# A change to a kernel

A Trainium2 kernel in Tile. Each change is traced through the code before it is run; then its result is given, and at the end why.

## The inputs

From the reference program:

~~~python
D_MODEL = 1024
BATCH = 1
SEQ = 512
DEPTH = 1
MIX_WIDTH = D_MODEL
MLSTM_WIDTH = D_MODEL // 2
MLSTM_HEADS = 4
MLSTM_HEAD_DIM = MLSTM_WIDTH // MLSTM_HEADS
CHUNK = 64
CONV_WIDTH = 4
POOL_WIDTH = MIX_WIDTH - MLSTM_WIDTH
POOL_WINDOWS = (2, 4, 8, 16)
POOL_GROUP = POOL_WIDTH // len(POOL_WINDOWS)
N_IN = 4 * MLSTM_WIDTH + 2 * MLSTM_HEADS + POOL_WIDTH
MEM_LEN = 256
XATTN_HEADS = 4
XATTN_HEAD_DIM = D_MODEL // XATTN_HEADS
N_EXPERTS = 16
N_GROUPS = 4
EXPERTS_PER_GROUP = N_EXPERTS // N_GROUPS
TOP_K = 2
D_EXPERT = D_MODEL // 4
MOE_BLOCK = 128
DEEPNORM_ALPHA = (2 * DEPTH) ** 0.25
DEEPNORM_BETA = (8 * DEPTH) ** -0.25
LN_EPS = 1e-5
GRID_W = 64
CTX_LEN = 256
N_MIXERS = 3
HY_ORDER = 2
HY_FILTER_WIDTH = 64
HY_EMB_DIM = 33
HY_INNER_MLPS = 2
HY_DECAY_TARGET = 1e-2
HY_SHORT_DECAY_PCT = 0.3
HY_LONG_DECAY_PCT = 1.5
RW_HEAD_DIM = 64
RW_HEADS = D_MODEL // RW_HEAD_DIM
RW_DECAY_LORA = max(32, int(round(1.8 * D_MODEL ** 0.5 / 32)) * 32)
RW_GN_EPS = 64e-5
def setup_inputs(seed=0):
    out = dict(first_inputs(seed))
    for name, value in second_inputs(seed + 1).items():
        if name != "x":
            out[name + "_2"] = value
    return out
def setup_inputs(seed=0):
    import zlib
    import numpy as np
    out = dict(_drawn_inputs(seed))
    spreads = {}
    factors = {'b_i': 64.0,
     'head_norm_g': 4.231,
     'router_bias': 2.877,
     'ln_moe_b': 2.857,
     'hy_b_in_2': 3.639,
     'hy_conv_b_2': 3.456,
     'hy_f_b1_2': 2.795,
     'hy_f_freq_2': 8.0,
     'hy_b_out_2': 3.732,
     'pool_scale': 3.311}
    for name, (base, spread) in spreads.items():
        noise = np.random.default_rng([zlib.crc32(name.encode()), seed]).standard_normal(out[name].shape)
        drawn = base * np.exp(spread * noise) if base else spread * noise
        out[name] = __import__('jax').numpy.asarray(drawn.astype(out[name].dtype))
    for name, factor in factors.items():
        out[name] = (out[name] * factor).astype(out[name].dtype)
    return out
~~~

## The kernel

This version passes the check below. Parts that the changes do not touch are left out, as marked.

~~~python
import math
from contextlib import contextmanager, nullcontext
import numpy as np
import concourse.bass as bass
import concourse.tile as tile
from concourse import mybir
F32 = mybir.dt.float32
F32R = mybir.dt.float32r
BF16 = mybir.dt.bfloat16
I32 = mybir.dt.int32
AF = mybir.ActivationFunctionType
ALU = mybir.AluOpType
AX = mybir.AxisListType
PSUM = bass.MemoryType.PSUM
DRAM = bass.MemoryType.DRAM
P = 128
S = 512
D = 1024
E = 16
NS = 64
CAP = 128
ALPHA = 2.0 ** 0.25
A1 = ()
DN = 4
TE = 13
A2 = (0,)
PERM = np.concatenate([np.arange(256), np.arange(511, 255, -1)])
def _cols(w, n=P):
    k, m = w.shape
    return w.reshape(k // P, P, m // n, n).transpose(2, 1, 0, 3)
def _rows(w, kk=2, n=512):
    k, m = w.shape
    return w.reshape(k // P // kk, kk, P, m // n, n).transpose(3, 0, 2, 1, 4).reshape(-1, P, kk, n)
def _pc(v):
    return v.reshape(-1, P).T
def _pad_cols(w, n):
    k, m = w.shape
    z = np.zeros((P, k // P, n), np.float32)
    z[:, :, :m] = w.reshape(k // P, P, m).transpose(1, 0, 2)
    return z
def _constants():
    c = {}
    c["ident"] = np.eye(P)
    c["tri"] = np.triu(np.ones((P, P)), 1)
    sg = np.zeros((P, 2, 4))
    sr = np.zeros((P, 16))
    for g in range(4):
        for h in range(4):
            sg[32 * g + h, 0, h] = 1
            sg[32 * g + 4 + h, 1, h] = 1
        for e in range(E):
            sr[32 * g + e, e] = 1
    c["sg"], c["sr"] = sg, sr
    sh = np.zeros((4, 4, P))
    for h in range(4):
        sh[h, h] = 1
    c["sh"] = sh
    pinv = np.zeros((P, 4, 16))
    for g, w in enumerate((2, 4, 8, 16)):
        pinv[:, g] = 1.0 / np.minimum(np.arange(1, 17), w)
    c["pinv"] = pinv
    rows, gw = S // 64, 64
    r = np.repeat(np.arange(rows), gw).astype(np.float64)
    q = np.tile(np.arange(gw), rows).astype(np.float64)
    om = 1.0 / (10000.0 ** (np.arange(256) / 256.0))
    place = np.concatenate([r == i for i in range(rows)] + [q == i for i in range(gw)] + [r >= 0]).reshape(-1, S)
    c["place"] = place[:, PERM].reshape(-1, 4, P)
    table = np.zeros((rows + gw, D))
    for n, m, o in ((rows, 0, 0), (gw, rows, 512)):
        a = np.arange(n)[:, None] * om
        table[m:m + n, o:o + 512] = np.concatenate([np.sin(a), np.cos(a)], 1)
    c["table"] = table
    j = np.arange(1, 257)
    tt = np.concatenate([j, 512 - j])
    tt[511] = 0
    f = np.linspace(1e-4, 15, 16).astype(np.float32).astype(np.float64)
    ang = f[None] * (2.0 * math.pi * tt / S)[:, None]
    c["feat"] = np.concatenate([(tt / (S - 1.0))[:, None], np.cos(ang), -np.sin(ang)], 1).T
    dl = np.abs(np.linspace(math.log(1e-2) / 1.5, math.log(1e-2) / 0.3, D))
    win = np.exp(-(tt / (S - 1.0))[:, None] * dl[None])
    win[511] = 0.0
    c["win"] = win.reshape(4, P, 2, 512).transpose(2, 1, 0, 3)
    fc = np.concatenate([np.arange(0, 512, 2), np.arange(1, 512, 2)]).astype(np.float64)
    fs = fc.copy()
# ... lines 85 to 108 left out
    eb[:, 2] = np.tile([4.0, 3.0, 2.0, 1.0], 4)
# ... lines 110 to 112 left out
def layout(i):
# ... lines 114 to 143 left out
    o["modb"] = g["mod_b_2"]
    o["wh"] = _cols(g["hy_w_in_2"][0])
    o["hbc"] = np.stack([_pc(g["hy_b_in_2"][0]), _pc(g["hy_conv_b_2"][0])]
                        + [_pc(g["hy_conv_w_2"][0, t]) for t in range(3)], 2)
    o["fw1"] = g["hy_f_w1_2"][0]
    o["fbq"] = np.stack([g["hy_f_b1_2"][0], g["hy_f_b2_2"][0, 0], g["hy_f_b2_2"][0, 1],
                         g["hy_f_freq_2"][0]], 1)
    o["fw2"] = g["hy_f_w2_2"][0].transpose(1, 0, 2)
    f3 = g["hy_f_w3_2"][0].reshape(64, 2, 2048)
    o["fw3"] = np.concatenate([f3, f3], 0)
    o["fbias"] = g["hy_f_bias_2"][0].reshape(1, 2048)
    o["who"] = _rows(g["hy_w_out_2"][0])
    o["rw2"] = _pad_cols(g["moe_router_2"][0], 32)
    w1 = g["moe_w1_2"][0].reshape(E, 8, P, 4, 512).transpose(0, 3, 2, 1, 4)
    w3 = g["moe_w3_2"][0].reshape(E, 8, P, 4, 512).transpose(0, 3, 2, 1, 4)
    o["w13"] = np.stack([w1[:, 0], w1[:, 1], w3[:, 0], w3[:, 1], w1[:, 2], w1[:, 3], w3[:, 2], w3[:, 3]], 1)
    o["w2"] = g["moe_w2_2"][0].reshape(E, 4, 4, P, D).transpose(0, 1, 3, 2, 4)
    return {k: np.ascontiguousarray(v, dtype=np.float32) for k, v in o.items()}
class Sp:
    def __init__(self, h, l):
        self.h, self.l = h, l
    def __getitem__(self, i):
        return Sp(self.h[i], self.l[i])
class Halves:
    def __init__(self, parts):
        self.parts = parts
    def __getitem__(self, i):
        return self.parts[i[1] // 4][(i[0], i[1] % 4) + tuple(i[2:])]
class Builder:
    def __init__(self, tc, T, out, dbg=None, upto=99):
        self.tc, self.nc, self.T, self.out = tc, tc.nc, T, out
        self.dbg, self.upto = dbg or {}, upto
        self.nev = 0
    def dump(self, name, ap):
        if name in self.dbg:
            self.nc.gpsimd.dma_start(self.dbg[name], ap)
    def cst(self, name, shape=None, src=None, eng=None):
        src = self.T[name] if src is None else src
        t = self.C.tile(list(src.shape) if shape is None else shape, F32, name="c_" + name, tag="c_" + name)
        (eng or self.nc.sync).dma_start(t, src)
        return t
    def mm(self, ps, a, b, first=True, last=True, skip=False):
        te = self.nc.tensor
        if isinstance(a, Sp):
            te.matmul(ps, a.h, b.h, start=first, stop=False, skip_group_check=skip)
            te.matmul(ps, a.h, b.l, start=False, stop=False, skip_group_check=skip)
            self.lastmm = te.matmul(ps, a.l, b.h, start=False, stop=last, skip_group_check=skip)
        else:
            te.matmul(ps, a, b, start=first, stop=last, skip_group_check=skip)
    def split(self, f, d, lo_eng=None, hi_eng=None):
        nc = self.nc
        if hi_eng is None:
            nc.scalar.activation(d.h, f, AF.Copy)
        else:
            hi_eng.tensor_copy(d.h, f)
        (lo_eng or nc.gpsimd).tensor_tensor(d.l, f, d.h.bitcast(F32), op=ALU.subtract)
        return d
    def evac_split(self, ps, d):
        self.evac = self.nc.scalar.activation(d.h, ps, AF.Copy)
        self.nc.vector.tensor_tensor(d.l, ps, d.h.bitcast(F32), op=ALU.subtract)
    def stage(self, src, eng=None):
        n = int(np.prod(src.shape[1:]))
        f = self.W.tile([P, 1024], F32, name="w", tag="w", bufs=self.nw)[:, :n]
        (eng or self.nc.sync).dma_start(f.rearrange("p (a b) -> p a b", b=src.shape[2]), src)
        return f
    def load_w(self, src, lo_eng=None, hi_eng=None, extra=None, eng=None, staged=None):
        f = self.stage(src, eng) if staged is None else staged
        n = f.shape[1]
        if extra is not None:
            t = extra
        else:
            self.nld += 1
            p = self.V if self.V and self.nld % 2 else self.W
            t = p.tile([P, 2, 1024], F32R, name="wh", tag="wh", bufs=3)
        r = lambda q: q[:, :n].rearrange("p (a b) -> p a b", b=src.shape[2])
        self.split(f, Sp(t[:, 0, :n], t[:, 1, :n]), lo_eng, hi_eng)
        return Sp(r(t[:, 0]), r(t[:, 1]))
    def load_f(self, src):
        return self.stage(src).rearrange("p (a b) -> p a b", b=src.shape[2])
    def psum(self, shape=None, name="ps"):
        return self.PS.tile(shape or [P, 512], F32, name=name, tag="ps", bufs=2)
    def psumt(self, name="pt"):
        return self.PS.tile([P, 512], F32, name=name, tag="pt", bufs=2)
    def psum2(self, name="pb"):
        return self.PS.tile([P, 2, 512], F32, name=name, tag="pb", bufs=2)
    def big(self, shape, dt=F32, name="A"):
        t = self.A.tile([P, 4128], dt, name=name, tag="A", bufs=self.na)
        n = int(np.prod(shape[1:]))
        v = t[:, :n]
        if len(shape) == 3:
            v = v.rearrange("p (a b) -> p a b", b=shape[2])
        elif len(shape) == 4:
            v = v.rearrange("p (a b c) -> p a b c", b=shape[2], c=shape[3])
        return v
    def bigsp(self, shape, name):
        return Sp(self.big(shape, F32R, name + "h"), self.big(shape, F32R, name + "l"))
    def wide(self, n=1024, name="wide"):
        return self.K.tile([P, 1024], F32, name=name, tag="row", bufs=self.nrow)[:, :n]
    def small(self, shape, name, dt=F32, bufs=4):
        return self.K.tile(shape, dt, name=name, tag=name, bufs=bufs)
    def work(self, n=512, dt=F32, name="wk"):
        t = self.K.tile([P, 520], dt, name=name, tag="wk", bufs=self.nwk)
        return t[:, :n]
    def rowbc(self, src_row, n=1024, eng=None):
        t = self.wide(n, "row")
        (eng or self.nc.sync).dma_start(t, src_row.to_broadcast([P, n]))
        return t
    def rsqrt(self, v, n, tag):
        y = self.small([P, n], tag + "y")
        self.lastpow = self.nc.gpsimd.tensor_tensor(y, v, self.mhalf[:, :n], op=ALU.pow)
        return y
    def ln_stats(self, r, eps):
        vec = self.nc.vector
        st = self.small([P, 2, 6], "lst")
        for h in range(2):
            vec.bn_stats(st[:, h], r[h] if isinstance(r, list) else r[:, h * 512:(h + 1) * 512])
        mv = self.small([P, 2], "lmv")
        vec.bn_aggr(mv, st.rearrange("p a b -> p (a b)"))
        ve = self.small([P, 1], "lve")
        vec.tensor_scalar(ve, mv[:, 1:2], eps, None, op0=ALU.add)
        return mv[:, 0:1], self.rsqrt(ve, 1, "l")
    def ln_stats_act(self, r, eps, junk):
        act, vec = self.nc.scalar, self.nc.vector
        s = self.small([P, 4], "lsa", bufs=2)
        act.activation(junk, r, AF.Copy, accum_out=s[:, 0:1])
        vec.tensor_scalar(s[:, 1:2], s[:, 0:1], 1.0 / D, None, op0=ALU.mult)
        vec.tensor_scalar(s[:, 2:3], s[:, 0:1], -1.0 / D, None, op0=ALU.mult)
        act.activation(junk, r, AF.Square, bias=s[:, 2:3], accum_out=s[:, 3:4])
        ve = self.small([P, 1], "lve")
        vec.tensor_scalar(ve, s[:, 3:4], 1.0 / D, eps, op0=ALU.mult, op1=ALU.add)
        return s[:, 1:2], self.rsqrt(ve, 1, "l")
    def ln_affine(self, r, eps, g, b, out=None, junk=None):
        vec = self.nc.vector
        mu, rs = self.ln_stats(r, eps) if junk is None else self.ln_stats_act(r, eps, junk)
        out = r if out is None else out
        vec.scalar_tensor_tensor(out, r, mu, g, op0=ALU.subtract, op1=ALU.mult)
        return vec.scalar_tensor_tensor(out, out, rs, b, op0=ALU.mult, op1=ALU.add)
    def ln_modulate(self, r, sc, sh, out, spread, sums=False):
        if not spread:
            return self.ln_affine(r, 1e-6, sc, sh, out=out, junk=out if sums else None)
        nc = self.nc
        mu, rs = self.ln_stats_act(r, 1e-6, out) if sums else self.ln_stats(r, 1e-6)
        nm = self.small([P, 1], "nmr")
        nc.vector.scalar_tensor_tensor(nm, mu, -1.0, rs, op0=ALU.mult, op1=ALU.mult)
        nc.scalar.activation(out, r, AF.Identity, bias=nm, scale=rs)
        nc.gpsimd.tensor_tensor(out, out, sc, op=ALU.mult)
        return nc.gpsimd.tensor_tensor(out, out, sh, op=ALU.add)
    def transpose_rows(self, src, j, d, scale=1.0):
        for h in range(2):
            ps = self.psumt()
            for k in range(4):
                c = (4 * h + k) * P
                self.turned = self.nc.tensor.transpose(ps[:, k * P:(k + 1) * P], src[:, c:c + P], self.ident)
            v = ps.rearrange("p (k t) -> p k t", t=P)
            t = slice(j * P, (j + 1) * P)
# ... lines 299 to 304 left out
    def phase(self, name):
        old = self.C
        with self.tc.tile_pool(name="ph" + name, bufs=1, side="right") as self.C:
            yield
        self.C = old
    def run(self):
        from contextlib import ExitStack
        tc, T = self.tc, self.T
        self.nw, self.nwh, self.na, self.nwk, self.nrow = 3, 6, 7, 5, 2
        with ExitStack() as st:
            self.C = st.enter_context(tc.tile_pool(name="C", bufs=1))
            self.K = st.enter_context(tc.tile_pool(name="K", bufs=2))
            self.A = st.enter_context(tc.tile_pool(name="A", bufs=1))
            self.PS = st.enter_context(tc.tile_pool(name="PS", bufs=2, space=PSUM))
            self.Z = st.enter_context(tc.tile_pool(name="Z", bufs=1))
            self.DR = st.enter_context(tc.tile_pool(name="DR", bufs=1, space=DRAM))
            self.setup()
            self.nw, self.nwf, self.V, self.nld = 3, 2, None, 0
            with ExitStack() as st:
                self.W = st.enter_context(tc.tile_pool(name="W", bufs=1))
                with self.phase("F"), tc.tile_pool(name="F", bufs=1) as self.F:
                    self.interleave((self.mixer(), 26), (self.filters(), 150))
                self.V = st.enter_context(tc.tile_pool(name="V", bufs=1))
# ... lines 328 to 355 left out
            if self.upto >= 6:
                with tc.tile_pool(name="W2", bufs=1, reuse_waits="tile") as self.W:
                    self.moe2(xr, hl, sv, af)
    def setup(self):
        nc = self.nc
        self.ident = self.cst("ident")
        self.ones = self.C.tile([P, P], F32, name="ones")
        nc.vector.memset(self.ones, 1.0)
        self.mhalf = self.C.tile([P, 4], F32, name="mhalf")
        nc.vector.memset(self.mhalf, -0.5)
        self.l1c = self.C.tile([P, 16], F32, name="l1c")
        self.hbc = self.cst("hbc")
        self.hw = self.C.tile([P, 24, 4], F32, name="hw")
    def interleave(self, *gens):
        live = [[g, 0.0, float(t)] for g, t in gens]
        while live:
            m = min(live, key=lambda q: q[1] / q[2])
            try:
                m[1] += next(m[0])
            except StopIteration:
                live.remove(m)
    def filters(self):
        nc, T = self.nc, self.T
        vec, act, pool, te = nc.vector, nc.scalar, nc.gpsimd, nc.tensor
        self.kd = self.DR.tile([2, 2, 4, P, 2, 512], F32, name="kd")
        self.kdb = self.DR.tile([2, 2, P, 512], F32, name="kdb")
# ... lines 382 to 409 left out
        ah = self.C.tile([P, 512], F32R, name="ah")
        act.activation(ah[:64], a, AF.Copy)
        vec.tensor_tensor(ah[64:], a, ah[:64].bitcast(F32), op=ALU.subtract)
        a0 = self.C.tile([64, 1], F32, name="a0")
        vec.tensor_copy(a0, a[:, 511:512])
        fkt = self.big([P, 2, 2, 1024], F32R, name="fk")
        for i in range(2):
            f = self.stage(T["fk"][:, 2 * i:2 * i + 2].rearrange("p f c k n -> p (f c) (k n)"))
            self.split(f, Sp(fkt[:, 0, i], fkt[:, 1, i]))
        v5 = lambda t: t.rearrange("p i (f c k n) -> p (i f) c k n", f=2, c=2, k=2)
        fk = Sp(v5(fkt[:, 0]), v5(fkt[:, 1]))
        kbt = self.C.tile([P, 2, 2, P], F32R, name="kb")
        kb = self.split(self.load_f(T["fkb"]), Sp(kbt[:, 0], kbt[:, 1]))
        yield 3
        fl = lambda t: t.rearrange("p a b -> p (a b)")
        for q in range(4):
            o, hf = q // 2, q % 2
            cols = slice(q * 512, (q + 1) * 512)
            bc = self.C.tile([P, 512], F32, name="bc")
            nc.sync.dma_start(bc, T["fbias"][:, cols].to_broadcast([P, 512]))
            h0 = self.C.tile([P, 512], F32, name="h0")
            for u in (1, 0):
# ... lines 432 to 440 left out
                wu = self.C.tile([P, 512], F32, name="wu", tag="fw", bufs=1)
                vec.tensor_tensor(wu, f3[:, 1], f3[:, 0], op=ALU.subtract if u else ALU.add)
                w3 = self.F.tile([P, 2, 512], F32R, name="w3", tag="w3", bufs=1)
# ... lines 444 to 460 left out
                yield 3
                if not u:
                    vec.tensor_tensor(sd[:, 0], sd[:, 0], sd[:, 1], op=ALU.max)
                    vec.tensor_tensor(sd[:, 0, 0:2], sd[:, 0, 0:2], sd[:, 0, 2:4], op=ALU.add)
# ... lines 465 to 494 left out
                if not u:
# ... lines 496 to 498 left out
                    ko = self.C.tile([P, 512], F32, name="kbo", tag="fw", bufs=1)
# ... lines 500 to 514 left out
    def ftile(self):
        return self.F.tile([P, 2, 512], F32, name="wf", tag="wf", bufs=self.nwf)
    def bigf(self, name):
        t = self.big([P, 2, 2048], F32R, name=name)
        v = lambda q: q.rearrange("p (a b c) -> p a b c", a=2, b=2)
        return Sp(v(t[:, 0]), v(t[:, 1]))
    def mixer(self):
        nc, T = self.nc, self.T
        vec, act, pool, te = nc.vector, nc.scalar, nc.gpsimd, nc.tensor
# ... lines 524 to 536 left out
        vec.tensor_scalar(hng, hng, 0.5, None, op0=ALU.mult)
# ... lines 538 to 543 left out
        mr = self.C.tile([4, 512], F32, name="mr")
        gc = self.C.tile([P, 4, 64], F32, name="gc")
        pv_ = {}
        def proj(src, name):
            w = self.load_w(src)
            p = self.psum(name=name)
            for k in range(8):
                self.mm(p, w[:, k], x[:, k], k == 0, k == 7)
            return p
# ... lines 553 to 577 left out
        def gates2(gn):
            p = self.psumt("pgt")
            for j in range(4):
                te.transpose(p[:, j * 64:(j + 1) * 64], gn[:, j * P:(j + 1) * P], self.ident[:64, :64])
            vec.tensor_copy(gc, p[:, :256].rearrange("p (j c) -> p j c", c=64))
        def proj_qk(u, h):
            p = proj(T["wqkvo"][4 * u + h], "pqk")
            z = self.work(520, name="z")
            vec.memset(z[:, 0:3], 0.0)
            act.activation(z[:, 3:515], p, AF.Copy)
            cw = conv[:, 4 * u + h]
            ac = self.work(name="ac")
            vec.tensor_scalar(ac, z[:, 0:512], cw[:, 0:1], None, op0=ALU.mult)
            for t in range(1, 4):
                vec.scalar_tensor_tensor(ac, z[:, t:t + 512], cw[:, t:t + 1], ac, op0=ALU.mult, op1=ALU.add)
            act.activation(qk[h % 2][u], ac, AF.Silu)
        def proj_v(h):
            p = proj(T["wqkvo"][8 + h], "pv")
            pv_[h] = self.work(name="vch")
            act.activation(pv_[h], p, AF.Copy)
        def proj_o(h):
            p = proj(T["wqkvo"][12 + h], "po")
            act.activation(sgt[h % 2], p, AF.Tanh, scale=0.5)
            vec.tensor_scalar(sgt[h % 2], sgt[h % 2], 1.0, hng[:, h:h + 1], op0=ALU.add, op1=ALU.mult)
        def head(h):
# ... lines 603 to 611 left out
            for i in range(4):
                n = S - i * P
                e = self.C.tile([P, n], F32, name=f"pp{i}", tag=f"pp{i}", bufs=1)
# ... lines 615 to 626 left out
            nv = self.C.tile([P, 4, 132], F32, name="nv", tag="nv", bufs=1)
# ... lines 628 to 660 left out
        def flip(m, p, s):
            for o, i in ((slice(0, 256), slice(0, 256)), (slice(256, 512), slice(511, 255, -1))):
                if len(s.shape) == 2 and s.shape[1] > 1:
                    vec.tensor_tensor(m[:, o], p[:, i], s[:, i], op=ALU.mult)
                else:
                    vec.tensor_scalar(m[:, o], p[:, i], s, None, op0=ALU.mult)
        def proj_u(g):
            p = proj(T["wu"][g], "pu")
            wnd = 2 << g
            u = self.work(name="u")
            act.activation(u, p, AF.Copy)
            s = u
            sp = 1
            while sp < wnd:
                s2 = self.work(name="s2")
                pool.tensor_tensor(s2[:, sp:], s[:, sp:], s[:, :S - sp], op=ALU.add)
                pool.tensor_copy(s2[:, :sp], s[:, :sp])
                s, sp = s2, 2 * sp
            pl = self.work(name="pl")
            vec.scalar_tensor_tensor(pl, s, 1.0 / wnd, u, op0=ALU.mult, op1=ALU.subtract)
            vec.tensor_tensor(s[:, :16], s[:, :16], pinv[:, g], op=ALU.mult)
            vec.tensor_tensor(pl[:, :16], s[:, :16], u[:, :16], op=ALU.subtract)
            pw = self.work(P, name="pw")
            nc.sync.dma_start(pw, T["pw"][:, g])
            return pw, pl
        def pool_out(g, pw, pl):
            p = self.psumt("ppm")
            self.mm(p, pw, pl)
            flip(mixed[:, 4 + g], p, psc[:, g:g + 1])
        def heads():
            for h in range(4):
                yield from head(h)
        hs, done = heads(), 0
        gn = gates()
        last = None
        for n in range(20):
            h, c = n // 4, n % 4
            if h < 4:
                (lambda: proj_v(h), lambda: proj_qk(0, h), lambda: proj_qk(1, h), lambda: proj_o(h))[c]()
            else:
                cur = (3 - c,) + proj_u(3 - c)
                if last:
                    pool_out(*last)
                last = cur
            yield 1
            if n == 1:
                gates2(gn)
            while done < 1.5 * (n + 1) - 4:
                next(hs, None)
                done += 1
                yield 0.2
        for _ in hs:
            yield 0.5
        pool_out(*last)
        self.dump("mixed", mixed)
    def mix_out(self, xr, x1):
        m, mixed = self.bigsp([P, 8, S], "mix"), self.mixed
        for j in range(4):
            t = slice(j * P, (j + 1) * P)
            self.split(mixed[:, :, t], m[:, :, t], (self.nc.vector, self.nc.gpsimd)[j % 2])
        self.proj_ln(m, self.T["wmix"], xr, 0, x1)
    def load_rows8(self, src, lo_eng=None):
        t = self.big([P, 2, 2, 1024], F32R, name="wx")
        return [[self.load_w(src[4 * n + k], lo_eng, extra=t[:, k] if n == 0 and k < 2 else None) for k in range(4)]
                for n in range(2)]
    def proj(self, a, w, j, name):
        pb = self.psum2(name)
        for n in range(2):
            for k in range(8):
                self.mm(pb[:, n], a[:, k, j * P:(j + 1) * P], w[n][k // 2][:, k % 2], k == 0, k == 7)
        return pb.rearrange("p a b -> p (a b)")
    def proj_ln(self, a, wsrc, xr, ln, d, xs=None):
        vec = self.nc.vector
        w = self.load_rows8(wsrc)
        if ln == 0:
            self.nc.sync.dma_start(xr, self.T["xr"])
        g = self.rowbc(self.T["lnr"][2 * ln:2 * ln + 1])
        b = self.rowbc(self.T["lnr"][2 * ln + 1:2 * ln + 2])
        for j in range(4):
            pb = self.proj(a, w, j, "pb")
            vec.scalar_tensor_tensor(xr[:, j], xr[:, j], ALPHA, pb, op0=ALU.mult, op1=ALU.add)
            self.last = self.ln_affine(xr[:, j], 1e-5, g, b)
            self.transpose_rows(xr[:, j], j, d)
            if xs is not None:
                self.split(xr[:, j], xs[:, j])
    def modulation(self):
        nc, T = self.nc, self.T
        vec, te = nc.vector, nc.tensor
        c = self.small([P, 8], "mc", bufs=1)
        nc.sync.dma_start(c, T["cT"])
        nc.scalar.activation(c, c, AF.Silu)
        self.md = self.DR.tile([6, 4, 256], F32, name="md")
        for i in range(6):
            acc = self.C.tile([P, D], F32, name="macc", tag="macc", bufs=1)
            for k in range(8):
                w = self.C.tile([P, D], F32, name="wm", tag="wm", bufs=2)
                nc.sync.dma_start(w, T["modw"][i, k])
                if k == 0:
                    vec.tensor_scalar(acc, w, c[:, :1], None, op0=ALU.mult)
                else:
                    vec.scalar_tensor_tensor(acc, w, c[:, k:k + 1], acc, op0=ALU.mult, op1=ALU.add)
                if k < 7:
                    yield
            b = self.wide(name="mb")[:1]
            nc.sync.dma_start(b, T["modb"][:, i * D:(i + 1) * D])
            p = self.psumt("pmd")[:, :256]
            for w, lhs in ((acc, self.ones[:, :32]), (b, self.ones[:1, :32])):
                for g in range(4):
                    te.matmul(p[32 * g:32 * g + 32], lhs, w[:, g * 256:(g + 1) * 256], start=w is acc, stop=w is b)
            r = self.work(256, name="ms")
            nc.scalar.activation(r, p, AF.Copy, bias=1.0 if i in (1, 2, 4, 5) else 0.0)
            for g in range(4):
                nc.sync.dma_start(self.md[i, g:g + 1], r[32 * g:32 * g + 1])
            yield
    def mdrow(self, i):
        return self.md[i].rearrange("g c -> (g c)")[None].to_broadcast([P, D])
    def modrow(self, i):
        return self.rowbc(self.mdrow(i))
    def attention(self, x):
        nc, T = self.nc, self.T
        vec, act, te = nc.vector, nc.scalar, nc.tensor
        mod = self.modulation()
        mt = self.big([P, 2, 2, 1024], F32R, name="mem")
        for i in range(2):
            f = self.stage(T["memT"][:, 4 * i:4 * i + 4])
            self.split(f, Sp(mt[:, 0, i], mt[:, 1, i]))
        r8 = lambda t: t.rearrange("p a (k m) -> p (a k) m", k=4)
        mem = Sp(r8(mt[:, 0]), r8(mt[:, 1]))
        kv = self.big([P, 2, 2048], name="kv")
        kT = kv[:, 0].rearrange("p (c m) -> p c m", m=256)
        vm = kv[:, 1].rearrange("p (j c) -> p j c", j=2)
        for ck in range(4):
            p = self.psum(name="pkm").rearrange("p (i m) -> p i m", i=2)
            for i in range(2):
                w = self.load_w(T["wk"][2 * ck + i])
                for k in range(8):
                    self.mm(p[:, i], w[:, k], mem[:, k], k == 0, k == 7)
# ... lines 798 to 801 left out
        for c in range(8):
            w = self.load_w(T["wq"][c])
            p = self.psum(name="pq")
            for k in range(8):
# ... lines 806 to 811 left out
        for it in range(8):
# ... lines 813 to 838 left out
            if it % 2:
                n, b = it // 4, (it // 2) % 2
                if b == 0:
                    wv = [self.load_w(T["wvv"][4 * n + kk]) for kk in range(4)]
                pv = self.psum(name="pvm")
                for k in range(8):
# ... lines 845 to 855 left out
    def moe1(self, xr, xT, xs):
        nc, T, tc = self.nc, self.T, self.tc
        vec, act, te, pool = nc.vector, nc.scalar, nc.tensor, nc.gpsimd
        sm = lambda sh, n, dt=F32: self.C.tile([P] + sh, dt, name=n)
        rw, sr, tri = self.cst("rw"), self.cst("sr"), self.cst("tri")
        gt4, eb, i128 = self.cst("gt4"), self.cst("eb"), self.cst("i128")
        rb = self.C.tile([P, 16], F32, name="rb")
# ... lines 863 to 867 left out
        self.yd = yd = self.DR.tile([E * CAP + 1, D], F32, name="yd")
# ... lines 869 to 882 left out
        vec.tensor_scalar(sc, sc, 1.0, None, op0=ALU.add)
# ... lines 884 to 901 left out
        vec.tensor_reduce(gx, gs, axis=AX.X, op=ALU.max)
        b4 = lambda a: a[:, :, None].to_broadcast([P, 4, 4])
        tt(gk, gs, b4(gx), op=ALU.is_equal)
        tt(gk, gk, eb[:, 2, :].rearrange("p (j g) -> p j g", g=4), op=ALU.mult)
        vec.tensor_reduce(gx, gk, axis=AX.X, op=ALU.max)
# ... lines 907 to 916 left out
        vec.tensor_reduce(cn, cm, axis=AX.X, op=ALU.add)
# ... lines 918 to 935 left out
        vec.tensor_reduce(gx, wt, axis=AX.X, op=ALU.add)
# ... lines 937 to 943 left out
        def rows_of(pr):
            oh = ohs[:, pr % 2].rearrange("p (j u c) -> p j u c", j=4, u=2)
            eq = tt(oh, i128[:, None, None, :].to_broadcast([P, 4, 2, CAP]),
                    sv[:, :, 2 * pr:2 * pr + 2, None].to_broadcast([P, 4, 2, CAP]), op=ALU.is_equal)
            return oh, self.big([P, 8, 2, 2 * CAP], F32R, name="xe"), pr, eq
        def gates(cur):
# ... lines 950 to 953 left out
            gr = self.C.tile([32, 256], F32, name="gr")
# ... lines 955 to 977 left out
        gather(cur, 0)
        gather(cur, 4)
        gt = gates(cur)
        ready = cur[3]
        for j in range(4):
            pool.tensor_scalar(xr[:, j], xr[:, j], ALPHA, None, op0=ALU.mult)
        over = sm([4, E], "over")
        ig = sm([2, 4], "ig", I32)
        def up(e, pair):
            xe = pair[1][:, :, :, (e % 2) * CAP:(e % 2 + 1) * CAP]
            w = []
            for i in range(4):
                with tc.issue_after(after[4 * e + i > 2].ins) if e < 2 else nullcontext():
                    w.append(self.load_w(T["wgu"][e, i], lo_eng=vec))
            p = self.psum(name="pgu")
            for k in range(8):
                self.mm(p, Sp(xe[:, k, 0], xe[:, k, 1]), w[k // 2][:, k % 2], k == 0, k == 7)
            hb = self.work(256, name="hb")
            act.activation(hb, p[:, :256], AF.Silu)
            tt(hb, hb, p[:, 256:], op=ALU.mult)
            return hb
        def turn(e, hb):
            pt = self.psum(name="pht2")
            for k in range(2):
                te.transpose(pt[:, k * P:(k + 1) * P], hb[:, k * P:(k + 1) * P], self.ident)
            ht = hts[:, e % 2].rearrange("p (a k s) -> p a k s", a=2, k=2)
            ht = Sp(ht[:, 0], ht[:, 1])
            self.evac_split(pt[:, :256].rearrange("p (k s) -> p k s", k=2), ht)
            return ht
        def down(e, ht, gate):
            t = self.big([P, 2, 2, 1024], F32R, name="wx") if e > 1 else [None] * 4
            w = [self.load_w(T["wd"][e, i], lo_eng=vec, extra=t[:, i] if e > 1 else None) for i in range(2)]
            pb = self.psum2("pye")
            for n in range(2):
                for k in range(2):
                    self.mm(pb[:, n], ht[:, k], w[k][:, 0, n * 512:(n + 1) * 512], k == 0, k == 1)
            o = self.wide(name="ye")
            act.activation(o, pb.rearrange("p a b -> p (a b)"), AF.Copy, scale=gate)
            nc.scalar.dma_start(yd[e * CAP:(e + 1) * CAP], o)
            return o
        def where():
            tr = sm([2, 4, E], "tr")
            vec.tensor_scalar(tr[:, 1], sv, float(CAP), None, op0=ALU.is_le)
            e16 = lambda r: eb[:, r][:, None].to_broadcast([P, 4, E])
            vec.scalar_tensor_tensor(tr[:, 0], sv, -1.0, e16(0), op0=ALU.add, op1=ALU.add)
            tt(tr[:, 0], tr[:, 0], tr[:, 1], op=ALU.mult)
            tt(over, wt, tr[:, 1], op=ALU.mult)
            tt(over, wt, over, op=ALU.subtract)
            sb = sm([2, 4, E], "sb")
            tt(sb[:, 0], mk, e16(1), op=ALU.mult)
            vec.tensor_reduce(gx, sb[:, 0], axis=AX.X, op=ALU.max)
            tt(sb[:, 1], sb[:, 0], gx[:, :, None].to_broadcast([P, 4, E]), op=ALU.is_equal)
            tt(sb[:, 0], mk, sb[:, 1], op=ALU.subtract)
            pk = sm([2, 4], "pk")
            for u in range(2):
                tt(sb[:, u], tr[:, 0], sb[:, u], op=ALU.mult)
            vec.tensor_reduce(pk, sb, axis=AX.X, op=ALU.add)
            vec.tensor_scalar(ig, pk, float(E * CAP), None, op0=ALU.add)
        hb = nxt = None
        after = self.last, ready
        for e in range(E + 1):
            u = e % 2
            if nxt and u == 0 and e < E:
                cur, gt, nxt = nxt, gn, None
            if e < E:
                h2 = up(e, cur)
            if e == 0:
                where()
                ov = self.big([P, 3584], name="ov")
                vec.memset(ov[:, :1], 0.0)
                pq = self.psum2("pq")
                vec.memset(pq[:, 0, :1], 0.0)
                with tc.If(nc.values_load(cint[0:1, 0:1], min_val=0, max_val=S) > CAP):
                    self.overflow(xr, xT, over, ov, pq)
            if u == 0 and e + 2 < E:
                nxt = rows_of(e // 2 + 1)
                gn = gates(nxt)
            if hb is not None:
                ht = turn(e - 1, hb)
            if nxt:
                gather(nxt, 4 * u)
            if hb is not None:
                o = down(e - 1, ht, gate)
            hb, gate = h2, gt[u]
            if e == TE:
                t = self.big([P, 5 * 512], name="table")
                place, table, three = t[:73, :512].rearrange("p (j t) -> p j t", j=4), t[:73, 512:1536], t[:65, 1536:]
                nc.gpsimd.dma_start(place, T["place"])
                nc.gpsimd.dma_start(table[:72], T["table"])
                nc.gpsimd.dma_start(table[72:73], T["lnr"][5:6])
                for i, src in enumerate((T["lnr"][4:5], self.mdrow(1)[:1], self.mdrow(0)[:1])):
                    nc.gpsimd.dma_start(three[32 * i:32 * i + 1], src)
                tables = place, table, three
        self.early = [self.load_w(T["wh"][c], vec) for c in range(2)]
        return ig, tables
    def overflow(self, xr, xT, over, ov, pq):
        nc, T = self.nc, self.T
        vec, act, te = nc.vector, nc.scalar, nc.tensor
        w = ov[:, :1024].rearrange("p (k n) -> p k n", k=2)
        wd = ov[:, 1024:3072].rearrange("p (k n) -> p k n", k=2)
        hb, ht = ov[:, 3072:3328], ov[:, 3328:3584]
        for e in range(E):
            nc.sync.dma_start(wd, T["wd"][e].rearrange("k p a n -> p (k a) n"))
            for jj in (0, 2):
                for i in range(4):
                    nc.sync.dma_start(w, T["wgu"][e, i])
                    for j in (jj, jj + 1):
                        for k in range(2):
                            self.mm(pq[:, j % 2], xT[:, 2 * i + k, j * P:(j + 1) * P], w[:, k],
                                    i + k == 0, i + k == 4)
                for j in (jj, jj + 1):
                    p = pq[:, j % 2]
                    act.activation(hb, p[:, :256], AF.Silu)
                    vec.tensor_tensor(hb, hb, p[:, 256:], op=ALU.mult)
                    vec.tensor_scalar(hb, hb, over[:, j, e:e + 1], None, op0=ALU.mult)
                    for k in range(2):
                        te.transpose(p[:, k * P:(k + 1) * P], hb[:, k * P:(k + 1) * P], self.ident)
                    act.activation(ht, p[:, :256], AF.Copy)
                    for n in range(2):
                        c = slice(n * 512, (n + 1) * 512)
                        for k in range(2):
                            self.mm(p, ht[:, k * P:(k + 1) * P], wd[:, k, c], k == 0, k == 1)
                        vec.tensor_tensor(xr[:, j, c], xr[:, j, c], p, op=ALU.add)
    def combine(self, xr, ig, tables):
        nc, T = self.nc, self.T
        vec, act, pool = nc.vector, nc.scalar, nc.gpsimd
        place, table, three = tables
        rows = self.big([P, 3, D], name="rows3")
        pe = self.big([P, 4, D], name="pe")
        one = lambda i: (self.ones[32 * i:32 * i + 1], three[32 * i:32 * i + 1], rows[:, i])
        where = lambda j: (place[:, j], table, pe[:, j])
        done = []
        def spread(a, b, o):
            p = self.psum2("prw")
            for n in range(2):
                nc.tensor.matmul(p[:, n], a, b[:, n * 512:(n + 1) * 512])
            done.append(act.activation(o, p.rearrange("p a b -> p (a b)"), AF.Copy))
        with self.tc.issue_after(self.lastmm.ins):
            for t in (one(0), where(0), one(1), one(2), where(1)):
                spread(*t)
        g, sc, sh = (rows[:, i] for i in range(3))
        ys = self.big([P, 4, D], name="ys")
        prev = None
        for j in range(4):
            for u, o in enumerate((xr, ys)):
                with self.tc.issue_after(prev.ins) if prev else nullcontext():
                    prev = pool.indirect_dma_start(
                        out=o[:, j], out_offset=None, in_=self.yd,
                        in_offset=bass.IndirectOffsetOnAxis(ap=ig[:, u, j:j + 1], axis=0),
                        compute_op=(ALU.add, ALU.bypass)[u])
        hl = self.bigsp([P, 8, S], "hl")
        def norms(j):
            vec.tensor_tensor(xr[:, j], xr[:, j], ys[:, j], op=ALU.add)
            last.append(self.ln_affine(xr[:, j], 1e-5, g, pe[:, j]))
            mo = self.wide(name="mo")
            last.append(self.ln_modulate(xr[:, j], sc, sh, mo, False))
            return mo
# ... lines 1135 to 1152 left out
    def hyena_first(self, hl, loads):
        q = [self.psum(name="phy") for _ in range(2)]
        for _ in range(2):
            t = self.psum2("phy2")
            q += [t[:, 0], t[:, 1]]
        ws, ins = self.early, [i.ins for i in (self.evac, self.lastpow)]
        fs = []
        with self.tc.issue_after(loads.ins):
            fs = [self.stage(self.T["wh"][c], self.nc.scalar) for c in range(2, 5)]
        with self.tc.issue_after(ins[0]), self.tc.issue_after(ins[1]):
            ws += [self.load_w(self.T["wh"][c], eng=self.nc.scalar, staged=f)
                   for c, f in zip(range(2, 6), fs + [None])]
        for w, p in zip(ws, q):
# ... lines 1166 to 1168 left out
    def hyena(self, hl, first):
        nc, T = self.nc, self.T
        vec, act, te, pool = nc.vector, nc.scalar, nc.tensor, nc.gpsimd
# ... lines 1172 to 1177 left out
        def rows_v(c, f):
            pt = self.psumt("pef")
            for b in range(4):
                te.transpose(pt[:, b * P:(b + 1) * P], f[:, b * P:(b + 1) * P], self.ident)
            s = slice((c % 4) * P, (c % 4 + 1) * P)
            q = eo[c // 4]
            self.evac_split(pt.rearrange("p (b c) -> p b c", b=4), Sp(q[:, 0, :, s], q[:, 1, :, s]))
        def rows_x1(c, o):
            pt = self.psumt("px1")
            for b in range(4):
                te.transpose(pt[:, b * P:(b + 1) * P], o[:, b * P:(b + 1) * P], self.ident)
            act.activation(x1T[:, :, (c - 8) * P:(c - 7) * P], pt.rearrange("p (b c) -> p b c", b=4), AF.Copy)
        def ring(pool=None):
            return (pool or self.W).tile([P, 2, 1024], F32R, name="wh", tag="wh", bufs=3)
        def const(n, f, t, a):
            v = self.split(self.stage(T[n][:, f]), Sp(t[:, 0], t[:, 1]), vec)
            r = lambda q: q.rearrange("p (b c) -> p b c", b=a)
            return Sp(r(v.h), r(v.l))
        for c in range(24):
# ... lines 1197 to 1200 left out
            else:
                if c == 20:
                    df = [const("df", f, ring(self.V), 2)
                          for f in range(2)]
                w = self.load_w(T["wh"][c], extra=ring() if c >= 20 else None)
                p = self.psum(name="phy")
                for k in range(8):
# ... lines 1208 to 1224 left out
            if c < 8:
# ... lines 1226 to 1229 left out
                tt(f[:, 256:], o[:, :256], o[:, 256:], op=ALU.subtract)
                late = lambda c=c, f=f: rows_v(c, f)
            elif c < 16:
                late = lambda c=c, o=o: rows_x1(c, o)
        t = self.big([P, 2, 2, 1024], F32R, name="di")
        di = [const("di", f, t[:, f], 4) for f in range(2)]
        src = {}
        acc = {}
        z2 = []
        wo = []
        def forward(o, hf, ft):
# ... lines 1241 to 1247 left out
            for f in range(2):
                p = (self.psum, self.psumt)[ft % 2](name=f"px{f}")
                for k in range(2):
                    self.mm(p, df[f][:, k, ft * P:(ft + 1) * P], src[o, hf][:, 2 * f + k], k == 0, k == 1)
                xs.append(p)
            t = [self.C.tile([P, 512], F32, name=f"sp{i}", tag="sp", bufs=6) for i in range(4)]
            pt = ring().rearrange("p i (a c) -> p i a c", a=2)
            for i, (a, b, op) in enumerate(((kr, ki, ALU.add), (ki, kb, ALU.subtract))):
                tt(t[2 * i], xs[i], (kr, kb)[i], op=ALU.mult)
# ... lines 1257 to 1260 left out
        def low(r):
            for i in range(2):
                tt(r[2][:, i, 1], r[i], r[2][:, i, 0].bitcast(F32), op=ALU.subtract)
            return [Sp(r[2][:, i, 0], r[2][:, i, 1]) for i in range(2)]
        def inverse(o, hf, ft, pr):
# ... lines 1266 to 1272 left out
            else:
                for c in range(4):
                    for f in range(2):
                        self.mm(a[c // 2][:, c % 2, f * 256:(f + 1) * 256], pr[f][:, c * P:(c + 1) * P],
                                di[f][:, ft], ft == 0 and f == 0, ft == 3 and f == 1, skip=True)
        def middle(hf):
            a, s = acc[0, hf], slice(hf * 512, hf * 512 + 512)
# ... lines 1280 to 1283 left out
            q = self.big([P, 2, 4, 512], F32R, name="e2")
            src[1, hf] = d = Sp(q[:, 0], q[:, 1])
            def half(b):
                p, m = slice(b, None, 2), x1T[:, b::2, s]
                tt(e[:, b], h[:, b], h[:, 2 + b], op=ALU.add)
                pool.tensor_tensor(e[:, 2 + b], h[:, b], h[:, 2 + b], op=ALU.subtract)
                tt(e[:, p], e[:, p], m, op=ALU.mult)
                pool.tensor_tensor(h[:, b], e[:, b], e[:, 2 + b], op=ALU.add)
                tt(h[:, 2 + b], e[:, b], e[:, 2 + b], op=ALU.subtract)
                self.split(h[:, p], Sp(d.h[:, p], d.l[:, p]), vec)
# ... lines 1294 to 1303 left out
            def half(c2):
                if hf:
                    y, ob = a[c2], self.work(name="ob").rearrange("p (c t) -> p c t", c=2)
                    act.activation(ob, y[:, :, 256:], AF.Copy)
                else:
                    y, ob = t[:, c2], t[:, c2, :, 256:]
                zc = self.wide(name="zc").rearrange("p (c t) -> p c t", c=2)
                tt(zc[:, :, :256], y[:, :, :256], ob, op=ALU.add)
                tt(zc[:, :, 256:], y[:, :, :256], ob, op=ALU.subtract)
                (vec if hf else pool).tensor_tensor(zc, zc, x2[:, 4 * hf + 2 * c2:4 * hf + 2 * c2 + 2], op=ALU.mult)
                self.split(zc, z2[hf][:, 2 * c2:2 * c2 + 2], vec)
            for i in range(2):
                half(i)
        for hf in range(2):
            src[0, hf] = Sp(eo[hf][:, 0], eo[hf][:, 1])
        steps = [(o, hf, ft) for o in range(2) for hf in range(2) for ft in range(4)]
        raw, prs = {}, {}
        for n in range(len(steps) + 2):
            if n in (10, 12, 14):
                if not wo:
                    t = self.big([P, 2, 2, 1024], F32R, name="wx")
                    t = [t[:, 0], t[:, 1], ring(self.V)]
                wo.append(self.load_w(T["who"][len(wo)], vec, extra=t[len(wo)]))
            if n < len(steps):
                raw[n] = forward(*steps[n])
            if 1 <= n <= len(steps):
                prs[n - 1] = low(raw.pop(n - 1))
            if n >= 2:
                o, hf, ft = steps[n - 2]
                inverse(o, hf, ft, prs.pop(n - 2))
                if ft == 3:
                    (middle, final)[o](hf)
        wo += [self.load_w(T["who"][i], vec, extra=ring((self.V, self.W)[i % 2])) for i in range(3, 8)]
        return Halves(z2), [wo[:4], wo[4:]]
    def route2(self, xr, z2, w):
        nc, T = self.nc, self.T
        vec, act, te, pool = nc.vector, nc.scalar, nc.tensor, nc.gpsimd
# ... lines 1341 to 1351 left out
        aff = self.Z.tile([P, 4, E], F32, name="aff")
        sv = self.Z.tile([P, 4, E], F32, name="sv")
        at = self.C.tile([E, 3, S], F32, name="at")
# ... lines 1355 to 1358 left out
        def product(j, k0):
            if k0 == 0:
                if j < 2:
                    pbs[j] = [(self.psum, self.psumt)[j](name="pho") for _ in range(2)]
                else:
                    t = self.psum2("pho")
                    pbs[j] = [t[:, 0], t[:, 1]]
            for n in range(2):
                for k in range(k0, k0 + 4):
                    self.mm(pbs[j][n], z2[:, k, j * P:(j + 1) * P], w[n][k // 2][:, k % 2], k == 0, k == 7)
        def norms(j):
            for n in range(2):
                c = slice(n * 512, (n + 1) * 512)
                tt(hl[:, j, c], pbs[j][n], g2[:, c], op=ALU.mult)
                tt(xr[:, j, c], xr[:, j, c], hl[:, j, c], op=ALU.add)
            self.ln_affine(xr[:, j], 1e-5, g, b, junk=hl[:, j] if j in A1 else None)
            self.ln_modulate(xr[:, j], sc, sh, hl[:, j], j < 1, j in A2)
# ... lines 1376 to 1394 left out
        def columns(j):
            pt = self.psumt("pat")[:E, :P]
            te.transpose(pt, aff[:, j], self.ident)
            if j < 2:
                act.activation(at[:, 0, j * P:(j + 1) * P], pt, AF.Copy)
            else:
                n = 768 - j * P
                vec.tensor_copy(at[:, 0, n - P:n], pt[:, ::-1])
# ... lines 1403 to 1416 left out
        m8 = self.C.tile([E, 8], F32, name="m8")
# ... lines 1418 to 1430 left out
    def moe2(self, xr, hl, sv, aff):
        nc, T, tc = self.nc, self.T, self.tc
        vec, act, te, pool = nc.vector, nc.scalar, nc.tensor, nc.gpsimd
        tt = vec.tensor_tensor
        i64 = self.W.tile([P, NS], F32, name="i64", tag="i64")
        nc.sync.dma_start(i64, T["i128"][:, :NS])
        m5 = self.W.tile([P, 512], F32, name="m5", tag="m5")
# ... lines 1438 to 1440 left out
        def last_rows():
            for i in range(2):
                p = self.psum2("prw")
                for n in range(2):
                    r = self.W.tile([P, 512], F32, name="rw", tag="xe", bufs=2)[:1]
                    nc.sync.dma_start(r, T["lnr"][8 + i:9 + i, n * 512:(n + 1) * 512])
                    te.matmul(p[:, n], self.ones[:1], r)
                act.activation(gb[i].rearrange("p (a b) -> p a b", a=2), p, AF.Copy)
        ring = [self.big([P, 2, 2048], name="ra") for _ in range(5)]
        ring += [self.W.tile([P, 2, 2048], F32, name="r", tag="r", bufs=2) for _ in range(2)]
        ring = [t[:, i] for t in ring for i in range(2)]
        ring += [self.W.tile([P, 2048], F32, name="r1", tag="r1")]
        at = [0]
        def piece(src):
            t = ring[at[0] % len(ring)].rearrange("p (a b) -> p a b", b=src.shape[2])
            at[0] += 1
            nc.sync.dma_start(t, src)
            return t
        def gather(e):
            oh = self.W.tile([P, 4, NS], F32, name="oh", tag="oh", bufs=2)
# ... lines 1461 to 1472 left out
            xe = self.W.tile([P, 2, 4, NS], F32, name="xe", tag="xe", bufs=2)
# ... lines 1474 to 1476 left out
        for e in range(E):
            ht = self.W.tile([P, 8, P], F32, name="ht", tag="ht", bufs=2)
# ... lines 1479 to 1501 left out
            ct = self.W.tile([P, 512], F32, name="ct", tag="ct", bufs=2)
# ... lines 1503 to 1515 left out
            yt = self.W.tile([P, 512], F32, name="yt", tag="yt", bufs=2)
# ... lines 1517 to 1525 left out
            for j in range(4):
                pb = pbs[j]
                if e == E - 1 and j == 3:
                    for n in range(2):
                        te.matmul(pb[n], self.ident, xr[:, 3, n * 512:(n + 1) * 512], start=True, stop=False)
                if pb is None:
                    t = self.psum2("pcb")
                    pb = [t[:, n] for n in range(2)]
# ... lines 1534 to 1546 left out
def kernel(**inputs):
# ... lines 1548 to 1551 left out
    T = {n[3:]: nc.dram_tensor(n, a.shape, F32, kind="ExternalInput").ap() for n, a in arrays.items()}
    out = nc.dram_tensor("out_0", (P, 4, D), F32, kind="ExternalOutput").ap()
# ... lines 1554 to 1561 left out
~~~

## The check

Each version is built for the chip and then run in the instruction-level simulator with its race detector on. The run must end, and the outputs must be finite and agree with the reference within bounds. A version can fail by a data race, a semaphore race, a deadlock, NaN or inf, wrong values, a read of memory that it has not written, or a refusal by the build. The simulator fills memory that was never written with NaN and refuses most reads of bytes that still belong to an earlier tile. Tile gives a tile its slot at its first write; tiles of one tag take their slots in the order in which the code first writes them, while other ready work may be reordered; a deadlock over slots is found when the kernel is built.

## Change 1, to the kernel above

~~~diff
--- before.py
+++ after.py
@@ -23,6 +23,7 @@
 A1 = ()
 DN = 4
 TE = 13
+EA = 3
 A2 = (0,)
 PERM = np.concatenate([np.arange(256), np.arange(511, 255, -1)])
 def _cols(w, n=P):
@@ -203,7 +204,11 @@
         self.nc.vector.tensor_tensor(d.l, ps, d.h.bitcast(F32), op=ALU.subtract)
     def stage(self, src, eng=None):
         n = int(np.prod(src.shape[1:]))
-        f = self.W.tile([P, 1024], F32, name="w", tag="w", bufs=self.nw)[:, :n]
+        self.ns = getattr(self, "ns", 0) + 1
+        if getattr(self, "xst", None) is not None and self.ns % 4 == 0:
+            f = self.xst.tile([P, 1024], F32, name="w", tag="wS", bufs=1)[:, :n]
+        else:
+            f = self.W.tile([P, 1024], F32, name="w", tag="w", bufs=self.nw)[:, :n]
         (eng or self.nc.sync).dma_start(f.rearrange("p (a b) -> p a b", b=src.shape[2]), src)
         return f
     def load_w(self, src, lo_eng=None, hi_eng=None, extra=None, eng=None, staged=None):
@@ -719,10 +724,15 @@
             t = slice(j * P, (j + 1) * P)
             self.split(mixed[:, :, t], m[:, :, t], (self.nc.vector, self.nc.gpsimd)[j % 2])
         self.proj_ln(m, self.T["wmix"], xr, 0, x1)
-    def load_rows8(self, src, lo_eng=None):
+    def load_rows8(self, src, lo_eng=None, early=0):
+        ring = lambda p: p.tile([P, 2, 1024], F32R, name="wh", tag="wh", bufs=3)
+        w = [self.load_w(src[i], None, extra=ring(self.W)) for i in range(early)]
         t = self.big([P, 2, 2, 1024], F32R, name="wx")
-        return [[self.load_w(src[4 * n + k], lo_eng, extra=t[:, k] if n == 0 and k < 2 else None) for k in range(4)]
-                for n in range(2)]
+        w += [self.load_w(src[i], lo_eng, extra=t[:, i - early]) for i in range(early, early + 2)]
+        w += [self.load_w(src[i], lo_eng, extra=ring((self.V, self.W)[i % 2 and not early])) for i in range(early + 2, 8)]
+        if early:
+            self.nld = 1
+        return [w[:4], w[4:]]
     def proj(self, a, w, j, name):
         pb = self.psum2(name)
         for n in range(2):
@@ -731,7 +741,7 @@
         return pb.rearrange("p a b -> p (a b)")
     def proj_ln(self, a, wsrc, xr, ln, d, xs=None):
         vec = self.nc.vector
-        w = self.load_rows8(wsrc)
+        w = self.load_rows8(wsrc, vec, 0 if ln else EA)
         if ln == 0:
             self.nc.sync.dma_start(xr, self.T["xr"])
         g = self.rowbc(self.T["lnr"][2 * ln:2 * ln + 1])
@@ -1033,6 +1043,7 @@
                 tt(sb[:, u], tr[:, 0], sb[:, u], op=ALU.mult)
             vec.tensor_reduce(pk, sb, axis=AX.X, op=ALU.add)
             vec.tensor_scalar(ig, pk, float(E * CAP), None, op0=ALU.add)
+        self.xst = self.C
         hb = nxt = None
         after = self.last, ready
         for e in range(E + 1):
@@ -1068,6 +1079,7 @@
                 for i, src in enumerate((T["lnr"][4:5], self.mdrow(1)[:1], self.mdrow(0)[:1])):
                     nc.gpsimd.dma_start(three[32 * i:32 * i + 1], src)
                 tables = place, table, three
+        self.xst = None
         self.early = [self.load_w(T["wh"][c], vec) for c in range(2)]
         return ig, tables
     def overflow(self, xr, xT, over, ov, pq):
~~~

### Trace

1. Hunks in order.
 - `EA = 3` is a module constant.
 - `stage` counts calls in `self.ns`. When `self.xst` is set and the count is a multiple of 4, the buffer is a [P, 1024] F32 tile of tag `wS`, bufs=1, from `self.xst`; otherwise it is tag `w` as before.
 - `load_rows8` takes `early`, passes an explicit ring tile or A slice to every load, and sets `self.nld = 1` if `early`.
 - `proj_ln` calls it with `vec` and `0 if ln else EA`.
 - `moe1` sets `self.xst = self.C` before the expert loop and `None` after it.
 No PSUM bank and no hand-written semaphore is touched.

2. New names. `self.ns` is read through `getattr(self, "ns", 0)`, so call one gives 1. `self.xst` is read through `getattr(..., None)` and has no other writer than the two lines in `moe1`. The printed methods include neither `ns` nor `xst`, and the module constant `NS` is a different name. Every stage call before the expert loop therefore still takes tag `w`.

3. `load_rows8` with early=3 (`wmix`). `w = [self.load_w(src[i], None, extra=ring(self.W)) for i in range(early)]` handles i=0,1,2 in W `wh` slots. Then `t[:, i - early]` for i=3,4 gives t[:, 0] and t[:, 1], each [P, 2, 1024] F32R, the shape `load_w` slices as `t[:, 0, :n]` with n = 2·512 = 1024. For i=5,6,7 the selector is `i % 2 and not early`: i=5 gives False, i=6 gives 0, i=7 gives False, so all three come from V. Live at once: 3 in W, 2 slices of one A slot, 3 in V, against bufs=3 in each ring. All eight fit.

4. With early=0 the first comprehension is empty, i=0,1 use t[:, 0] and t[:, 1], and i=2..7 select 0, True, 0, True, 0, True: V, W, V, W, V, W. That is three in each ring, again exactly bufs=3. No fourth tile of either ring is requested before the matmuls that use the first three.

5. Values. `_rows` orders the first axis as n-block, then k-block: 2·4 = 8 pieces. `[w[:4], w[4:]]` keeps piece 4n+k at w[n][k], the index `proj` reads as `w[n][k // 2][:, k % 2]`. The old nested list had the same index. Order is preserved by concatenation.

6. Does V exist when the wmix loads ask for it? `self.V` is entered right after the F block closes; the call to `mix_out` is in left-out lines 328 to 355. The old path tolerated `self.V` being None and the new `ring(self.V)` does not, so the question is real. `attention` and `hyena` run in that later stretch, and `self.mixer()` itself contains no call of `mix_out`, whose input `self.mixed` is complete only when the mixer generator ends with `self.dump("mixed", mixed)`. The interleave inside F consumes that generator, and the printed next statement enters V. The exact call line is unseen, but the printed order puts V first.

7. Slot cycle at wmix? The A-tag order in code is mixh, mixl, then `wx`, unchanged: the early loads take no A slot and merely precede `wx`. The W `wh` slots they want were held by mixer projections, whose matmuls depend on nothing in `mix_out`. The stage buffers drain through `split`: ScalarE writes d.h, then GpSimd for the early three or VectorE for the other five writes d.l. All operands lie in SBUF, so GpSimd is legal. No wait runs backwards.

8. Parity after `self.nld = 1`. The next counted load makes it 2, hence W; then 3, hence V. Any run of consecutive counted loads still alternates. `wv` holds four: two and two. `up` holds four: two and two. `down` for e=0,1 adds one and one. `early` plus the four in `hyena_first` makes six: three and three whichever ring starts. Whether left-out lines of `attention` hold an odd number of tiles cannot be seen; with the printed holders no ring exceeds three.

9. The expert loop and `wS`. Each trip calls stage four times in `up` and, from e=1, twice in `down`. Let staged load m be a multiple of 4: it takes `wS`; m+1, m+2, m+3 take the three `w` slots (nw is printed as 3); m+4 wants `wS` again and waits for load m's split. Load m+5 wants one of the three `w` slots again, that of m+1 if the splits release in order. If they do, in steady state every stage waits on the load four earlier, where before it was three earlier. A middle trip, e=7, makes six calls, so one or two of them use `wS`; the last trip, e=16, makes only the two of `down`.

10. Could the single slot close a loop? Release of `wS` needs the ScalarE and VectorE halves of `split`, which need a destination: a `wh` slot freed by earlier matmuls, or the `wx` A slot for e>1. Those users precede the load in code. For e<2, `issue_after(after[...].ins)` orders VectorE work behind `self.last` or `ready`, both traced before the loop. Each split follows its stage directly in `load_w`, so no second `wS` tile is held open. Dependencies run from earlier to later code only.

11. Does the stage tile outlive its pool or get read unwritten? The DMA writes `f[:, :n]` through the rearranged view and `split` reads the same n columns; for `up` and `down` n is src.shape[1]·shape[2] of a load cut to `w[:, :n]`. The tile's release depends on all its accessors, so the next DMA into `wS` waits for both readers. `self.xst = None` precedes `self.early`, and `hyena_first`, which holds three staged tiles at once, falls back wholly to W with three slots. Nothing later touches `wS`.

12. Space. `wS` adds 1024·4 = 4096 bytes per partition to the pool `self.C` names in `moe1`. The SBUF page of the Trainium skill gives about 208 KiB usable. Printed parts: A 7·16512 = 115584, the two `wh` rings 49152, `w` 12288, `row` 8192, `wk` 10400, together 195616 of about 212,800. The rest (the router tiles, any resized count) lies partly in left-out lines, so the total cannot be formed. This is the main residual risk, leading to a build refusal.

13. DMA completion. Moving a quarter of the stages to another tile leaves them on `nc.sync`; the DMA page of the Trainium skill warns that one queue does not order completion. The consumers wait through Tile's tracking of the tile, not through queue order, so no reader depends on it.

14. Weighing. Indices, rings, slot lifetimes and resets all close. The riskiest new access is the reused `wS` buffer, closed by `split` reading it inside the same `load_w` and by the tile release. The remaining doubt is 4 KiB of unseen space. The forecast is a pass.

Verdict before the run: it passes the check (chance of passing: 77 in 100).

### Result

The version passed the check.

## Why change 1 passed

A near version deadlocked:

~~~text
DeadlockException: Deadlock detected!
Tile pb_2196 (needed by I-2197, InstMatmult from kernel.py::189) is waiting for a slot of tag 'pb' (without tag= or offset=, a tile's tag is its name) of pool 'PS' (bufs=2); all of that tag's slots are held by pb_2046, pb_2121.
Tile wh_2038 (needed by I-2039, InstActivation from kernel.py::197) is waiting for a slot of tag 'wh' (without tag= or offset=, a tile's tag is its name) of pool 'W' (bufs=3); all of that tag's slots are held by wh_2002, wh_2007, wh_2028.
[cut]
~~~

From that version to this one:

~~~diff
--- before.py
+++ after.py
@@ -24,5 +24,5 @@
 DN = 4
 TE = 13
-EA = 2
+EA = 3
 A2 = (0,)
 PERM = np.concatenate([np.arange(256), np.arange(511, 255, -1)])
@@ -726,8 +726,11 @@
         self.proj_ln(m, self.T["wmix"], xr, 0, x1)
     def load_rows8(self, src, lo_eng=None, early=0):
-        ring = lambda: self.W.tile([P, 2, 1024], F32R, name="wh", tag="wh", bufs=3)
-        w = [self.load_w(src[i], lo_eng, extra=ring()) for i in range(early)]
+        ring = lambda p: p.tile([P, 2, 1024], F32R, name="wh", tag="wh", bufs=3)
+        w = [self.load_w(src[i], None, extra=ring(self.W)) for i in range(early)]
         t = self.big([P, 2, 2, 1024], F32R, name="wx")
-        w += [self.load_w(src[i], lo_eng, extra=t[:, i - early] if i < early + 2 else None) for i in range(early, 8)]
+        w += [self.load_w(src[i], lo_eng, extra=t[:, i - early]) for i in range(early, early + 2)]
+        w += [self.load_w(src[i], lo_eng, extra=ring((self.V, self.W)[i % 2 and not early])) for i in range(early + 2, 8)]
+        if early:
+            self.nld = 1
         return [w[:4], w[4:]]
     def proj(self, a, w, j, name):
~~~

The easiest break is the residency of the eight `wmix` pieces. `proj_ln` loads all eight, then every row block j runs `proj` over all of them, so no `wh` tile is free before block 3's matmuls. A tag gives at most its `bufs` slots, here 3 (from the code and the message).

In the near version EA = 2 put two pieces in W. Pieces 2 and 3 went to the `wx` slot, and the last four took `extra=None`, alternating through `nld`: two more went to W. W needed four slots. The message shows that: `wh_2038` waits in pool 'W' while `wh_2002`, `wh_2007` and `wh_2028` hold its three. The gaps fit early, early, two in `wx`, V, W, V, W (likely). `pb_2196` waiting on `pb_2046` and `pb_2121` is likely the downstream effect: blocks 0 and 1 cannot finish without the missing piece.

Here EA = 3 and `ring((self.V, self.W)[i % 2 and not early])` give W pieces 0 to 2, `wx` pieces 3 and 4, V pieces 5 to 7: 3, 2, 3. With early = 0 the picks alternate V and W, three each. The last `wh` request finds a free slot.

On a chip. No chip run of this version is shown, and a pass in the simulator leaves that open.

The trace in hindsight. The forecast was right. Steps 3 and 4 decided it: they count three `wh` tiles per ring for EA = 3 and for early = 0, exactly the limit the near version's four W tiles overran. The result settles the 4096-byte `wS` doubt of step 12: the build found space. It also settles that V existed when `wmix` asked for it (step 6), that the `nld` parity of step 8 caused no deadlock, and that `wS` closed no slot cycle. Steps 6, 8 and 12 rested partly on left-out lines and said so.

To carry over. When a change hand-places weight tiles that all stay live through a loop, count the tiles each ring receives, including those placed by a running parity counter, against that tag's `bufs`.
